# Rebalancing of the LayerNorm-1 to up-projection window across PE, ScalarE and VectorE, with a new last-half evacuation order and a retuned output tail

A Trainium2 kernel in raw Bass, reviewed for correctness before it was run.

## The reference

~~~python
import jax, jax.numpy as jnp
from jax import lax
import numpy as np
D_MODEL = 2048
BATCH = 1
SEQ = 512
DEPTH = 1
W_CONV = D_MODEL // 2
CONV_GROUPS = 8
W_MLSTM = D_MODEL - W_CONV
N_HEADS_M = 4
HEAD_DIM_M = W_MLSTM // N_HEADS_M
CONV_WIDTH = 3
CHUNK = 64
D_FF = 5632
LN_EPS = 1e-5
HEAD_NORM_EPS = 1e-6
N_IN = 3 * W_CONV + 4 * W_MLSTM + 2 * N_HEADS_M
kernel_name = "hybrid_shortconv_mlstm_convffn_deepnorm"
def causal_dwconv(u, w, b=None):
    s = u.shape[1]
    up = jnp.pad(u, ((0, 0), (CONV_WIDTH - 1, 0), (0, 0)))
    y = w[0] * up[:, 0:s]
    for j in range(1, CONV_WIDTH):
        y = y + w[j] * up[:, j:j + s]
    return y if b is None else y + b
def layer_norm(x, g, b):
    xf = x.astype(jnp.float32)
    mu = jnp.mean(xf, axis=-1, keepdims=True)
    var = jnp.mean(jnp.square(xf - mu), axis=-1, keepdims=True)
    y = (xf - mu) * lax.rsqrt(var + LN_EPS) * g.astype(jnp.float32) + b.astype(jnp.float32)
    return y.astype(x.dtype)
def head_layer_norm(h, g):
    mu = jnp.mean(h, axis=-1, keepdims=True)
    var = jnp.mean(jnp.square(h - mu), axis=-1, keepdims=True)
    return (h - mu) * lax.rsqrt(var + HEAD_NORM_EPS) * g.astype(jnp.float32)
def mlstm_chunkwise(q, k, v, i_pre, f_pre):
    f32 = jnp.float32
    bsz, s, nh, dh = q.shape
    nc = s // CHUNK
    def to_chunks(t):
        return t.astype(f32).reshape(bsz, nc, CHUNK, nh, dh).transpose(1, 0, 3, 2, 4)
    def gate_chunks(t):
        return t.astype(f32).reshape(bsz, nc, CHUNK, nh).transpose(1, 0, 3, 2)
    qc = to_chunks(q) * (dh ** -0.5)
    kc = to_chunks(k)
    vc = to_chunks(v)
    ic = gate_chunks(i_pre)
    lfc = gate_chunks(jax.nn.log_sigmoid(f_pre.astype(f32)))
    causal = jnp.tril(jnp.ones((CHUNK, CHUNK), dtype=bool))
    def step(carry, xs):
        c_state, n_state, m_state = carry
        qb, kb, vb, ib, lfb = xs
        bcum = jnp.cumsum(lfb, axis=-1)
        g_tot = bcum[..., -1]
        log_d = bcum[..., :, None] - bcum[..., None, :] + ib[..., None, :]
        log_d = jnp.where(causal, log_d, -jnp.inf)
        inter_log = bcum + m_state[..., None]
        m_t = jnp.maximum(inter_log, jnp.max(log_d, axis=-1))
        d_w = jnp.exp(log_d - m_t[..., None])
        scores = jnp.einsum('bhtd,bhsd->bhts', qb, kb) * d_w
        inter_w = jnp.exp(inter_log - m_t)
        num = (jnp.einsum('bhts,bhse->bhte', scores, vb)
               + inter_w[..., None] * jnp.einsum('bhtd,bhde->bhte', qb, c_state))
        den = jnp.sum(scores, axis=-1) + inter_w * jnp.einsum('bhtd,bhd->bht', qb, n_state)
        h = num / jnp.maximum(jnp.abs(den), jnp.exp(-m_t))[..., None]
        w_log = g_tot[..., None] - bcum + ib
        m_new = jnp.maximum(g_tot + m_state, jnp.max(w_log, axis=-1))
        w = jnp.exp(w_log - m_new[..., None])
        decay = jnp.exp(g_tot + m_state - m_new)
        c_new = decay[..., None, None] * c_state + jnp.einsum('bhs,bhsd,bhse->bhde', w, kb, vb)
        n_new = decay[..., None] * n_state + jnp.einsum('bhs,bhsd->bhd', w, kb)
        return (c_new, n_new, m_new), h
    init = (jnp.zeros((bsz, nh, dh, dh), f32),
            jnp.zeros((bsz, nh, dh), f32),
            jnp.zeros((bsz, nh), f32))
    _, h = lax.scan(step, init, (qc, kc, vc, ic, lfc))
    return h.transpose(1, 0, 3, 2, 4).reshape(bsz, s, nh, dh)
def hybrid_mixer(x, w_in, b_gates, w_sc_conv, mh_gain, w_out):
    bsz, s, _ = x.shape
    proj = jnp.einsum('bsd,dn->bsn', x, w_in)
    splits = [W_CONV, 2 * W_CONV, 3 * W_CONV,
              3 * W_CONV + W_MLSTM, 3 * W_CONV + 2 * W_MLSTM,
              3 * W_CONV + 3 * W_MLSTM, 3 * W_CONV + 4 * W_MLSTM]
    c_b, c_c, c_h, q, k, v, o, gates = jnp.split(proj, splits, axis=-1)
    y_conv = c_b * causal_dwconv(c_c * c_h, w_sc_conv)
    gates = gates + b_gates
    i_pre, f_pre = gates[..., :N_HEADS_M], gates[..., N_HEADS_M:]
    hd = (bsz, s, N_HEADS_M, HEAD_DIM_M)
    h = mlstm_chunkwise(q.reshape(hd), k.reshape(hd), v.reshape(hd), i_pre, f_pre)
    h = head_layer_norm(h, mh_gain.reshape(N_HEADS_M, HEAD_DIM_M))
    h = jax.nn.sigmoid(o.astype(jnp.float32)).reshape(hd) * h
    y_mlstm = h.reshape(bsz, s, W_MLSTM).astype(x.dtype)
    y = jnp.concatenate([y_conv, y_mlstm], axis=-1)
    return jnp.einsum('bsd,de->bse', y, w_out)
def conv_ffn(x, w_up, w_ffn_conv, b_ffn_conv, w_down):
    hid = jnp.einsum('bsd,df->bsf', x, w_up)
    hid = causal_dwconv(hid, w_ffn_conv, b_ffn_conv)
    val, gate = hid[..., :D_FF], hid[..., D_FF:]
    return jnp.einsum('bsf,fd->bsd', jax.nn.silu(gate) * val, w_down)
def setup_inputs(seed: int = 0) -> dict:
    key = jax.random.key(seed)
    ks = jax.random.split(key, 16)
    beta = (8 * DEPTH) ** -0.25
    nrm = jax.random.normal
    x = nrm(ks[0], (BATCH, SEQ, D_MODEL), jnp.float32)
    col_scale = jnp.ones((N_IN,), jnp.float32)
    col_scale = col_scale.at[2 * W_CONV:3 * W_CONV].set(beta)
    col_scale = col_scale.at[3 * W_CONV + 2 * W_MLSTM:3 * W_CONV + 3 * W_MLSTM].set(beta)
    w_in = nrm(ks[1], (DEPTH, D_MODEL, N_IN), jnp.float32) * (D_MODEL ** -0.5) * col_scale
    b_i = 0.1 * nrm(ks[2], (DEPTH, N_HEADS_M), jnp.float32)
    b_f = jnp.linspace(3.0, 6.0, N_HEADS_M, dtype=jnp.float32) + 0.1 * nrm(ks[3], (DEPTH, N_HEADS_M), jnp.float32)
    b_gates = jnp.concatenate([b_i, b_f], axis=-1)
    w_sc_conv = nrm(ks[4], (DEPTH, CONV_WIDTH, W_CONV), jnp.float32) * (CONV_WIDTH ** -0.5)
    mh_gain = 1.0 + 0.02 * nrm(ks[5], (DEPTH, W_MLSTM), jnp.float32)
    w_out = nrm(ks[6], (DEPTH, D_MODEL, D_MODEL), jnp.float32) * (D_MODEL ** -0.5) * beta
    ln1_g = 1.0 + 0.02 * nrm(ks[7], (DEPTH, D_MODEL), jnp.float32)
    ln1_b = 0.02 * nrm(ks[8], (DEPTH, D_MODEL), jnp.float32)
    w_up = nrm(ks[9], (DEPTH, D_MODEL, 2 * D_FF), jnp.float32) * (D_MODEL ** -0.5)
    w_ffn_conv = nrm(ks[10], (DEPTH, CONV_WIDTH, 2 * D_FF), jnp.float32) * (CONV_WIDTH ** -0.5)
    b_ffn_conv = 0.02 * nrm(ks[11], (DEPTH, 2 * D_FF), jnp.float32)
    w_down = nrm(ks[12], (DEPTH, D_FF, D_MODEL), jnp.float32) * (D_FF ** -0.5) * beta
    ln2_g = 1.0 + 0.02 * nrm(ks[13], (DEPTH, D_MODEL), jnp.float32)
    ln2_b = 0.02 * nrm(ks[14], (DEPTH, D_MODEL), jnp.float32)
    return {"x": x, "w_in": w_in, "b_gates": b_gates, "w_sc_conv": w_sc_conv,
            "mh_gain": mh_gain, "w_out": w_out, "ln1_g": ln1_g, "ln1_b": ln1_b,
            "w_up": w_up, "w_ffn_conv": w_ffn_conv, "b_ffn_conv": b_ffn_conv,
            "w_down": w_down, "ln2_g": ln2_g, "ln2_b": ln2_b}
def reference(x, w_in, b_gates, w_sc_conv, mh_gain, w_out, ln1_g, ln1_b,
              w_up, w_ffn_conv, b_ffn_conv, w_down, ln2_g, ln2_b):
    alpha = (2 * DEPTH) ** 0.25
    for l in range(DEPTH):
        mix = hybrid_mixer(x, w_in[l], b_gates[l], w_sc_conv[l], mh_gain[l], w_out[l])
        x = layer_norm(alpha * x + mix, ln1_g[l], ln1_b[l])
        ff = conv_ffn(x, w_up[l], w_ffn_conv[l], b_ffn_conv[l], w_down[l])
        x = layer_norm(alpha * x + ff, ln2_g[l], ln2_b[l])
    return x
_drawn_inputs = setup_inputs
def setup_inputs(seed=0):
    import zlib
    import numpy as np
    out = dict(_drawn_inputs(seed))
    spreads = {}
    factors = {'mh_gain': 21.367,
     'ln1_g': 2.709,
     'ln1_b': 2.721,
     'b_ffn_conv': 6.774,
     'ln2_g': 7.7,
     'ln2_b': 7.74}
    for name, (base, spread) in spreads.items():
        noise = np.random.default_rng([zlib.crc32(name.encode()), seed]).standard_normal(out[name].shape)
        drawn = base * np.exp(spread * noise) if base else spread * noise
        out[name] = __import__('jax').numpy.asarray(drawn.astype(out[name].dtype))
    for name, factor in factors.items():
        out[name] = (out[name] * factor).astype(out[name].dtype)
    return out
~~~

## The kernel before

This version passed the check below.

Parts that the change does not touch are left out, as marked.

~~~python
from contextlib import ExitStack
import concourse.bass as bass
from concourse import mybir
F32 = mybir.dt.float32
F32R = mybir.dt.float32r
ALU = mybir.AluOpType
ACT = mybir.ActivationFunctionType
P = 128
SEQ, D, W_CONV, W_ML, D_FF = 512, 2048, 1024, 1024, 5632
HEADS = 4
HD = W_ML // HEADS
TW = 2048
KD = D // P
NS = SEQ // P
ALPHA = 2.0 ** 0.25
LN_EPS, HEAD_EPS = 1e-5, 1e-6
Q_SCALE = float(HD) ** -0.5
RAW, SPLIT = 3, 2
FCH = 4
GROUPS = D_FF // P // FCH
BODY = 3 * FCH
TAIL = [1152, 1152, 1152, 1472]
FINISH_AT = [3, 4, 6, 7]
LAST_DOWN = [(0, 2), (1, 2), (0, 3), (1, 3), (2, 2), (2, 3), (3, 2), (3, 3)]
MIX = []
for _pair in range(HEADS // 2):
    MIX += [("v", _pair, q) for q in range(4)] + [("o", _pair, q) for q in range(4)]
    if _pair == 0:
        MIX += [("gates",)]
    MIX += [("qk", 2 * _pair + s, j) for s in range(2) for j in range(4)]
MIX += [("conv", c, j) for c in range(W_CONV // P) for j in range(3)]
N_MIX = len(MIX)
N_OUT = 2 * KD
OUT0 = N_MIX
FF0 = N_MIX + N_OUT
GR0 = FF0 + 2
CONV0 = MIX.index(("conv", 0, 0))
GATES = MIX.index(("gates",))
CONV_PEELED = 2
CONV_LOOP0 = CONV0 + 3 * CONV_PEELED
CONV_TURNS = (W_CONV // P - CONV_PEELED) // 2
assert CONV_LOOP0 % RAW == 0 and FF0 % RAW == 2 and FF0 % SPLIT == 1 and BODY % 6 == 0
LAST_QK = {MIX.index(("qk", h, 3)): h for h in range(HEADS)}
def window():
    steps, second = [], 0
    for m in range(0, 2 * KD, 2):
        half, k = m // KD, m % KD
        ahead = [m, m + 2, m + 4] if k == 0 else [m + 4]
        steps += [("turn", a) for a in ahead if a < KD * (half + 1)]
        steps += [(0, m), (0, m + 1)]
        for _ in range(SECOND[half][k // 2]):
            steps.append((1, second))
            second += 1
    return steps + [(1, m) for m in range(second, 2 * KD)]
SECOND = [[0, 0, 0, 2, 2, 2, 2, 8], [0, 0, 0, 0, 1, 1, 1, 1]]
WINDOW = window()
B_O, B_S, B_V, B_GATES, B_TURN = 0, 2, 4, 7, 1
X_PARTS = [(0, 1), (1, 2), (2, 4), (4, 8), (8, 12), (12, 16)]
SC_AT = [0, 512, 896, 1152]
SC_W = [SEQ - P * j for j in range(NS)]
SC_ALL = sum(SC_W)
Y_CONV = 4096
G_X0, G_X1, G_T1, G_T2 = Y_CONV, Y_CONV + 768, Y_CONV + 1536, Y_CONV + 2048
HN_AT = Y_CONV + 1792
SC_BUF = Y_CONV + 4096 - SC_ALL
def build(nc, x_t, x_rows, w_mix, w_out, w_up, w_down, b_gates, conv_w, gain, ln1_cols, ffn_conv,
          ln1_rows, ln2_rows, ident_in, head_rows_in, causal_in, out):
    ctx = ExitStack()
    with ctx:
        def sb(name, shape, dt=F32, scope=ctx):
            return scope.enter_context(nc.sbuf_tensor(name, shape, dt))
        def sem(name):
            return ctx.enter_context(nc.semaphore(name))
        raw = sb("raw", [P, RAW, TW])
        w_hi = sb("w_hi", [P, SPLIT, TW], F32R)
# ... lines 76 to 84 left out
        gain_c = sb("gain_c", [P, 8])
        ln1_c = sb("ln1_c", [P, 2, KD])
        fc = sb("fc", [P, 2 * D_FF // P * 4])
        gate_cols = sb("gate_cols", [P, 2, NS, HEADS])
# ... lines 89 to 91 left out
        std = sb("std", [P, NS])
        rstd = sb("rstd", [P, NS])
        nbias = sb("nbias", [P, NS])
        eps = sb("eps", [P, 2])
        uc = sb("uc", [P, 2 + SEQ])
# ... lines 97 to 114 left out
        ps = ctx.enter_context(nc.psum_tensor("ps", [P, 8, 512], F32))
# ... lines 116 to 121 left out
        x_raw = stream[:, :].rearrange("p (k t) -> p k t", k=KD)
        rows = stream[:, :].rearrange("p (c n) -> p c n", c=NS)
        consts_in = sem("consts_in")
        x_in = [sem(f"x_in{i}") for i in range(len(X_PARTS))]
# ... lines 126 to 139 left out
        scores_done, p_raw, p_h, p_l = sem("scores_done"), sem("p_raw"), sem("p_h"), sem("p_l")
        pv_done, norm_step, head_read = sem("pv_done"), sem("norm_step"), sem("head_read")
        head_var, head_std, y_ready = sem("head_var"), sem("head_std"), sem("y_ready")
        y_turned, ym_h, ym_l = sem("y_turned"), sem("ym_h"), sem("ym_l")
        conv_c, conv_u, conv_step, conv_y = sem("conv_c"), sem("conv_u"), sem("conv_step"), sem("conv_y")
        yc_h, yc_l = sem("yc_h"), sem("yc_l")
        z_ready, ln_step, ln_var, ln_std, zn_ready = sem("z_ready"), sem("ln_step"), sem("ln_var"), sem("ln_std"), sem("zn_ready")
        out_first = sem("out_first")
        x1_turned, x1_full_act, x1_full_dve = sem("x1_turned"), sem("x1_full_act"), sem("x1_full_dve")
        x1_h, x1_lo_pool, x1_lo_dve = sem("x1_h"), sem("x1_lo_pool"), sem("x1_lo_dve")
        rstd_step = sem("rstd_step")
        pool_step, res_ready = sem("pool_step"), sem("res_ready")
        ff_step, ff_conv, silu_done, prod_ready = sem("ff_step"), sem("ff_conv"), sem("silu_done"), sem("prod_ready")
        h_h, h_l, down_done, down_free = sem("h_h"), sem("h_l"), sem("down_done"), sem("down_free")
        tail_bias, tail_normed, tail_step = sem("tail_bias"), sem("tail_normed"), sem("tail_step")
        gained, out_dve, out_pool, stored = sem("gained"), sem("out_dve"), sem("out_pool"), sem("stored")
        def x1_piece(m):
            return x1_full[:, m % 8 // 2, m % 2 * 256:m % 2 * 256 + 256]
        def wait_x1_lo(eng, m):
            if m < KD or m % 2 == 0:
                eng.wait_ge(x1_lo_pool, m + 1 if m < KD else KD + (m - KD) // 2 + 1)
            else:
                eng.wait_ge(x1_lo_dve, (m - KD) // 2 + 1)
        def down_bank(c, q, last):
            return c if last and q == 3 else B_V + c
        def x1_bank(m):
            return 2 + m // 2 % 3 if m < KD else 2 + (m - KD) // 2 % 6
        block = ctx.enter_context(nc.Block())
        def conv_terms(eng, dst, src, pars, step, count):
            eng.tensor_scalar(dst[:, :], src[:, :], pars[2], pars[3], ALU.mult, ALU.add).then_inc(step, 1)
            for lag in (1, 2):
                eng.wait_ge(step, count + lag)
                last = eng.scalar_tensor_tensor(dst[:, lag:SEQ], src[:, 0:SEQ - lag], pars[2 - lag],
                                                dst[:, lag:SEQ], ALU.mult, ALU.add)
                if lag == 1:
                    last.then_inc(step, 1)
            return last
        @block.sync
        def _(sp):
            def load(src, n, s):
                if not (isinstance(n, int) and n < RAW):
                    sp.wait_ge(tile_lo, n - RAW + 1)
                sp.dma_start(raw[:, s % RAW, :], src).then_inc(raw_in[s % RAW], 16)
# ... lines 183 to 201 left out
            with sp.Fori(0, CONV_TURNS) as i:
                for j in range(6):
                    load(w_mix[bass.ds(i * 6 + (CONV_LOOP0 + j), 1)].rearrange("o p n -> (o p) n"),
                         i * 6 + (CONV_LOOP0 + j), CONV_LOOP0 + j)
            for i in range(N_OUT):
                k = i % KD
                r = W_CONV + k * P if k < 8 else (k - 8) * P
                load(w_out[r:r + P, :], OUT0 + i, OUT0 + i)
            load(w_up[0], FF0, FF0)
            load(w_up[1], FF0 + 1, FF0 + 1)
            def group(i, last):
                for j in range(6 if last else 8):
# ... lines 214 to 225 left out
            for c in range(NS):
                sp.wait_ge(out_dve, c + 1)
                sp.dma_start(out[c * P:(c + 1) * P, 0:TAIL[c]], rows[:, c, 0:TAIL[c]]).then_inc(stored, 16)
                sp.wait_ge(out_pool, c + 1)
                sp.dma_start(out[c * P:(c + 1) * P, TAIL[c]:D], rows[:, c, TAIL[c]:D]).then_inc(stored, 16)
            sp.wait_ge(stored, 32 * NS)
        @block.gpsimd
        def _(pool):
# ... lines 234 to 238 left out
            for dst, src in ((ident[:, :], ident_in), (causal[:, :], causal_in), (bg[:, :], b_gates),
                             (head_rows[:, :, :], head_rows_in), (cw[:, :, :], conv_w), (gain_c[:, :], gain),
                             (ln1_c[:, :, :], ln1_cols), (fc[:, :], ffn_conv)):
                pool.dma_start(dst, src).then_inc(consts_in, 16)
            pool.wait_ge(y_turned, 8)
            pool.dma_start(rows[:, 0:2, :], x_rows[0:2].rearrange("c p n -> p c n")).then_inc(res_in[0], 16)
            pool.wait_ge(yc_l, 8)
            pool.dma_start(rows[:, 2:4, :], x_rows[2:4].rearrange("c p n -> p c n")).then_inc(res_in[1], 16)
            pool.wait_ge(tile_done, FF0)
            for r in range(2):
                pool.dma_start(ln_rows[:, r, :], ln1_rows[r].partition_broadcast(P)).then_inc(ln1_in, 16)
# ... lines 250 to 257 left out
            for c in range(NS):
                pool.tensor_tensor(rows[:, c, :], rows[:, c, :], ln_rows[:, 0, :], ALU.mult).then_inc(pool_step, 1)
                pool.wait_ge(pool_step, c + 2)
                pool.tensor_tensor(rows[:, c, :], rows[:, c, :], ln_rows[:, 1, :], ALU.add).then_inc(res_ready, 1)
            pool.wait_ge(ln2_in, 32)
            for c in range(NS):
                part = rows[:, c, TAIL[c]:D]
                pool.wait_ge(tail_normed, c + 1)
                pool.tensor_tensor(part, part, ln_rows[:, 0, TAIL[c]:D], ALU.mult).then_inc(tail_step, 1)
                pool.wait_ge(tail_step, c + 1)
                pool.tensor_tensor(part, part, ln_rows[:, 1, TAIL[c]:D], ALU.add).then_inc(out_pool, 1)
        @block.scalar
        def _(act):
            def split(n, s, third):
                act.wait_ge(raw_in[s % RAW], third * 16 + (16 if s % RAW else 0))
                if not (isinstance(n, int) and n < SPLIT):
# ... lines 274 to 285 left out
            def mix_work(n):
                kind = MIX[n]
                h = LAST_QK.get(n)
                if n == GATES:
                    act.wait_ge(gate_dve, 5)
                    act.activation(g_x1[:, 256:768], g_x1[:, 256:768], ACT.Exp, scale=-1.0).then_inc(gate_act, 1)
                    act.wait_ge(gate_act, 1)
                    act.activation(g_x1[:, 256:768], g_x1[:, 256:768], ACT.Ln, bias=1.0).then_inc(gate_act, 1)
                if kind[0] == "v" and kind[2] == 3:
                    act.wait_ge(tile_done, n + 1)
# ... lines 296 to 309 left out
                if n == GATES + 3:
                    act.wait_ge(gate_dve, 28)
                    act.activation(g_t2, g_t2, ACT.Exp, scale=-1.0).then_inc(gate_act, 1)
                if h is not None:
                    act.wait_ge(decay_arg, h + 1)
                    act.activation(sc, sc, ACT.Exp, scale=-1.0).then_inc(decay_exp, 1)
                if n - 1 in LAST_QK:
                    h = LAST_QK[n - 1]
# ... lines 318 to 321 left out
                if n - 2 in LAST_QK:
                    act.wait_ge(head_var, LAST_QK[n - 2] + 1)
                    act.activation(std[:, :], mv[:, :, 1], ACT.Sqrt, bias=eps[:, 0:1]).then_inc(head_std, 1)
            def conv_work(chunk, part):
                if part == 0:
                    act.wait_ge(tile_done, chunk * 3 + (CONV0 + 1))
                    if not isinstance(chunk, int) or chunk > 0:
                        act.wait_ge(conv_u, chunk)
                    act.activation(ux[:, :], ps[:, B_V, :], ACT.Copy).then_inc(conv_c, 1)
            def turn_y(m):
                act.wait_ge(y_turned, m + 1)
                act.activation(ym_hi[:, m, :], ps[:, m % 4, :], ACT.Copy, scale=gain_c[:, m:m + 1]).then_inc(ym_h, 1)
            act.wait_ge(pads, 5)
            act.activation(std[:, 0:1], eps[:, 0:1], ACT.Copy)
# ... lines 336 to 345 left out
            for k in range(4, 8):
                split_x(k)
            split(1, 1, 0)
            act.wait_ge(consts_in, 16 * 8)
            for n in range(CONV_LOOP0):
                if n < 2:
                    for k in range(8 + 4 * n, 12 + 4 * n):
                        split_x(k)
                split(n + 2, n + 2, (n + 2) // 3)
                if n >= CONV0:
                    if n - 1 in LAST_QK or n - 2 in LAST_QK:
                        mix_work(n)
                    conv_work(*MIX[n][1:])
# ... lines 359 to 366 left out
            with act.Fori(0, CONV_TURNS) as i:
                for j in range(6):
                    split(i * 6 + (CONV_LOOP0 + j + 2), CONV_LOOP0 + j + 2, i * 2 + (CONV_LOOP0 + j + 2) // 3)
                    conv_work(i * 2 + (CONV_PEELED + j // 3), j % 3)
            def ln_sqrt(done, first, last):
                act.wait_ge(ln_var, done)
                act.activation(std[:, first:last], mv[:, first:last, 1], ACT.Sqrt, bias=eps[:, 1:2]).then_inc(ln_std, 1)
            for i in range(N_OUT - 1):
                n = OUT0 + i + 2
                split(n, n, n // 3)
                if i == KD + 1:
                    ln_sqrt(1, 0, 2)
                if i < 8:
                    act.wait_ge(tile_done, OUT0)
                    act.wait_ge(conv_y, 8)
                    act.activation(act_hi[:, :, i, :], y_cv[:, i, :].rearrange("p (a t) -> p a t", a=2),
                                   ACT.Copy).then_inc(yc_h, 1)
            def x1_full_piece(m):
                act.wait_ge(x1_turned, m // 2 + 1)
                if m >= 8:
                    wait_x1_lo(act, m - 8)
                act.activation(x1_piece(m), ps[:, x1_bank(m), m % 2 * 256:m % 2 * 256 + 256], ACT.Identity,
                               bias=ln1_c[:, 1, m:m + 1], scale=ln1_c[:, 0, m:m + 1]).then_inc(x1_full_act, 1)
            def x1_hi_piece(m):
                if m < KD:
                    act.wait_ge(x1_full_act, m + 1)
                else:
                    act.wait_ge(x1_full_dve, m - KD + 1)
                act.activation(act_hi[:, m // KD, m % KD, :], x1_piece(m), ACT.Copy).then_inc(x1_h, 1)
            split(FF0 + 1, FF0 + 1, (FF0 + 1) // 3)
            for m in range(KD + 1):
                if m < KD:
                    x1_full_piece(m)
                if m:
                    x1_hi_piece(m - 1)
                if m == 10:
                    ln_sqrt(2, 2, 4)
            for m in range(KD, 2 * KD):
                x1_hi_piece(m)
            def hidden(i, pair):
                act.wait_ge(ff_conv, i * 8 + (2 * pair + 2))
                act.activation(f_silu[:, :], f_gate[:, :], ACT.Silu).then_inc(silu_done, 1)
                act.wait_ge(prod_ready, i * 4 + (pair + 1))
                if pair == 0:
                    act.wait_ge(tile_done, i * BODY + GR0)
                act.activation(h_hi[:, pair, :], f_prod[:, :], ACT.Copy).then_inc(h_h, 1)
            def group(i, last):
                hidden(i, 0)
                for j in range(BODY - 2 * last):
                    if not (last and j >= BODY - 4):
                        s = GR0 + j + 2
                        split(i * BODY + s, s, i * 4 + s // 3)
                    if j < 6 and j % 2:
                        hidden(i, j // 2 + 1)
            split(GR0, GR0, GR0 // 3)
            split(GR0 + 1, GR0 + 1, (GR0 + 1) // 3)
            with act.Fori(0, GROUPS - 1) as i:
                group(i, False)
            group(GROUPS - 1, True)
            for c in range(NS + 1):
                if c < NS:
                    ln_sqrt(3 + c, c, c + 1)
                if c:
                    act.wait_ge(tail_bias, c)
                    part = rows[:, c - 1, TAIL[c - 1]:D]
                    act.activation(part, part, ACT.Identity,
                                   bias=nbias[:, c - 1:c], scale=rstd[:, c - 1:c]).then_inc(tail_normed, 1)
        @block.vector
        def _(dve):
            def split(n, s):
                dve.wait_ge(tile_hi, n + 1)
                dve.tensor_tensor(w_lo[:, s % SPLIT, :], raw[:, s % RAW, :], w_hi[:, s % SPLIT, :].bitcast(F32),
                                  ALU.subtract).then_inc(tile_lo, 1)
            def split_first(q):
                dve.wait_ge(first_hi, q + 1)
                at = slice(512 * q, 512 * q + 512)
                dve.tensor_tensor(w_lo[:, 0, at], raw[:, 0, at], w_hi[:, 0, at].bitcast(F32), ALU.subtract).then_inc(first_lo, 1)
            def split_x(k):
                dve.wait_ge(x_hi, k + 1)
                dve.tensor_tensor(act_lo[:, :, k, :], x_raw[:, k, :].rearrange("p (a t) -> p a t", a=2),
                                  act_hi[:, :, k, :].bitcast(F32), ALU.subtract).then_inc(x_lo, 1)
            def doubling(first, last, op, count):
                for s in range(first, last):
                    src, dst = (g_x0, g_x1) if s % 2 == 0 else (g_x1, g_x0)
                    dve.wait_ge(gate_dve, count + s - first)
# ... lines 452 to 474 left out
            def norm_heads(h):
# ... lines 476 to 496 left out
                dve.wait_ge(head_std, h + 1)
                dve.reciprocal(rstd[:, :], std[:, :]).then_inc(norm_step, 1)
                dve.wait_ge(norm_step, t + 9)
                for c in range(NS):
                    dve.tensor_scalar(hn[:, c, :], hn[:, c, :], mv[:, c, 0:1], rstd[:, c:c + 1], ALU.subtract,
                                      ALU.mult).then_inc(norm_step, 1)
                for c in range(NS):
# ... lines 504 to 542 left out
            def mix_work_b(n):
# ... lines 544 to 566 left out
                if n - 2 in LAST_QK:
                    norm_heads(LAST_QK[n - 2])
            def conv_work(chunk, part):
                if part == 1:
                    dve.wait_ge(tile_done, chunk * 3 + (CONV0 + 2))
                    dve.wait_ge(conv_c, chunk + 1)
# ... lines 573 to 576 left out
                    for lag in (1, 2):
                        dve.wait_ge(conv_step, chunk * 3 + lag)
                        dve.scalar_tensor_tensor(ut[:, :], uc[:, 2 - lag:2 - lag + SEQ], w[:, 2 - lag:3 - lag], ut[:, :],
                                                 ALU.mult, ALU.add).then_inc(conv_step, 1)
                if part == 2:
                    dve.wait_ge(tile_done, chunk * 3 + (CONV0 + 3))
                    dve.wait_ge(conv_step, chunk * 3 + 3)
# ... lines 584 to 600 left out
            for k in range(4, 8):
                split_x(k)
            split(1, 1)
            for n in range(CONV_LOOP0):
                if n < 2:
                    for k in range(8 + 4 * n, 12 + 4 * n):
                        split_x(k)
                if n < CONV0 or n - 1 in LAST_QK:
                    mix_work(n)
                split(n + 2, n + 2)
                mix_work_b(n)
                if n >= CONV0:
# ... lines 613 to 621 left out
            with dve.Fori(0, CONV_TURNS) as i:
                for j in range(6):
                    if j % 3 == 1:
                        split(i * 6 + (CONV_LOOP0 + j + 2), CONV_LOOP0 + j + 2)
                    conv_work(i * 2 + (CONV_PEELED + j // 3), j % 3)
                    if j % 3 != 1:
                        split(i * 6 + (CONV_LOOP0 + j + 2), CONV_LOOP0 + j + 2)
            def ln_stats(c):
                for q in range(4):
                    dve.bn_stats(bstat[:, c, q, :], rows[:, c, 512 * q:512 * q + 512]).then_inc(ln_step, 1)
                dve.wait_ge(ln_step, 4 * (c + 1))
                last = dve.bn_aggr(mv[:, c, :], bstat[:, c, :, :].rearrange("p a b -> p (a b)"))
                if c % 2:
                    last.then_inc(ln_var, 1)
            def ln_norm(c):
                if c % 2 == 0:
                    dve.wait_ge(ln_std, c // 2 + 1)
                    dve.reciprocal(rstd[:, c:c + 2], std[:, c:c + 2]).then_inc(rstd_step, 1)
                    dve.wait_ge(rstd_step, c // 2 + 1)
                dve.tensor_scalar(rows[:, c, :], rows[:, c, :], mv[:, c, 0:1], rstd[:, c:c + 1], ALU.subtract,
                                  ALU.mult).then_inc(zn_ready, 1)
            for i in range(N_OUT):
                n = OUT0 + i + 2
                if i < N_OUT - 1 and i != KD - 1:
                    split(n, n)
                if i < 8:
                    dve.wait_ge(yc_h, i + 1)
                    dve.tensor_tensor(act_lo[:, :, i, :], y_cv[:, i, :].rearrange("p (a t) -> p a t", a=2),
                                      act_hi[:, :, i, :].bitcast(F32), ALU.subtract).then_inc(yc_l, 1)
                if i % KD == KD - 1:
                    half = i // KD
                    dve.wait_ge(res_in[half], 16)
                    for b in range(8):
                        if b == 0 and half:
                            dve.wait_ge(out_first, 1)
                        if b == 4 * half:
                            dve.wait_ge(tile_done, OUT0 + i + 1)
                        if b == 4 and half:
                            dve.wait_ge(z_ready, 12)
                            ln_stats(2)
                        x = rows[:, 2 * half + b // 4, 512 * (b % 4):512 * (b % 4) + 512]
                        dve.scalar_tensor_tensor(x, x, ALPHA, ps[:, b, :], ALU.mult, ALU.add).then_inc(z_ready, 1)
                        if b == 3 and half == 0:
                            split(n, n)
                if i in (KD, KD + 1):
                    dve.wait_ge(z_ready, 8)
                    ln_stats(i - KD)
                if i in (KD + 2, KD + 3):
                    ln_norm(i - KD - 2)
            dve.wait_ge(z_ready, 16)
            split(FF0 + 1, FF0 + 1)
            ln_stats(3)
            ln_norm(2)
            ln_norm(3)
            for k in range(KD + 2):
                m = KD + k
                if k < KD:
                    dve.wait_ge(x1_turned, m // 2 + 1)
                    wait_x1_lo(dve, m - 8)
                    dve.tensor_scalar(x1_piece(m), ps[:, x1_bank(m), m % 2 * 256:m % 2 * 256 + 256], ln1_c[:, 0, k:k + 1],
                                      ln1_c[:, 1, k:k + 1], ALU.mult, ALU.add).then_inc(x1_full_dve, 1)
                if k >= 2 and k % 2:
                    dve.wait_ge(x1_h, m - 1)
                    dve.tensor_tensor(act_lo[:, 1, k - 2, :], x1_piece(m - 2), act_hi[:, 1, k - 2, :].bitcast(F32),
                                      ALU.subtract).then_inc(x1_lo_dve, 1)
            def up_work(i, t, static):
                dst = f_gate if t % 2 else f_val
                if static:
                    c = (8 * i + t) * 4
                    pars = [fc[:, c + r:c + r + 1] for r in range(4)]
                else:
                    pars = [fc[:, bass.ds(i * 32 + (4 * t + r), 1)] for r in range(4)]
                up = i * 8 + t
                if t % 2:
                    if not static or i or t > 1:
                        dve.wait_ge(silu_done, i * 4 + t // 2)
                elif not static or i or t:
                    dve.wait_ge(prod_ready, i * 4 + t // 2)
                last = conv_terms(dve, dst, ps[:, t % 2, :], pars, ff_step, up * 2)
                last.then_inc(ff_conv, 1)
            def hidden(i, pair):
                dve.wait_ge(silu_done, i * 4 + (pair + 1))
                dve.wait_ge(ff_conv, i * 8 + (2 * pair + 1))
                if not (isinstance(i, int) and i == 0 and pair == 0):
                    dve.wait_ge(h_h, i * 4 + pair)
                dve.tensor_tensor(f_prod[:, :], f_silu[:, :], f_val[:, :], ALU.mult).then_inc(prod_ready, 1)
# ... lines 708 to 711 left out
            def finish(c):
                part = rows[:, c, 0:TAIL[c]]
                dve.wait_ge(ln_std, 3 + c)
                dve.reciprocal(rstd[:, c:c + 1], std[:, c:c + 1]).then_inc(rstd_step, 1)
                dve.wait_ge(rstd_step, 3 + c)
                dve.scalar_tensor_tensor(nbias[:, c:c + 1], mv[:, c, 0:1], -1.0, rstd[:, c:c + 1], ALU.mult,
                                         ALU.mult).then_inc(tail_bias, 1)
                dve.wait_ge(ln2_in, 32)
                dve.scalar_tensor_tensor(part, part, mv[:, c, 0:1], ln_rows[:, 0, 0:TAIL[c]], ALU.subtract,
                                         ALU.mult).then_inc(gained, 1)
                dve.wait_ge(gained, c + 1)
                dve.scalar_tensor_tensor(part, part, rstd[:, c:c + 1], ln_rows[:, 1, 0:TAIL[c]], ALU.mult,
                                         ALU.add).then_inc(out_dve, 1)
            def down_add(c, q, added, last):
                x = rows[:, c, 512 * q:512 * q + 512]
                dve.tensor_tensor(x, x, ps[:, down_bank(c, q, last), :], ALU.add).then_inc(down_free, 1)
                if last:
                    dve.wait_ge(down_free, added)
                    dve.bn_stats(bstat[:, c, q, :], x).then_inc(ln_step, 1)
            def group(i, last):
                hidden(i, 0)
                for j in range((BODY - 4) if last else BODY):
                    up = (j + 2) % 8
                    is_up = j < (6 if last else 8)
                    if is_up:
                        dve.wait_ge(tile_done, i * BODY + (GR0 + 1 + j))
                        up_work(i if j < 6 else i + 1, up, last)
                        if not (last and j == 5):
                            split(i * BODY + (GR0 + 2 + j), GR0 + j + 2)
                    if j < 6 and j % 2:
                        hidden(i, j // 2 + 1)
                    if last and j == 5:
                        split(i * BODY + (GR0 + 2 + j), GR0 + j + 2)
                    if not is_up:
                        q = j - (6 if last else 8)
                        if q == 0:
                            dve.wait_ge(res_ready, NS)
                        for c in range(NS):
# ... lines 750 to 753 left out
                            down_add(c, q, i * 16 + NS + 4 * q + c + 1, last)
                        split(i * BODY + (GR0 + 2 + j), GR0 + j + 2)
                if last:
                    for n, (c, q) in enumerate(LAST_DOWN):
                        dve.wait_ge(down_done, i * 12 + 6 + n + 1)
                        down_add(c, q, i * 16 + NS + 8 + n + 1, last)
# ... lines 760 to 764 left out
            dve.sem_inc(down_free, NS)
            dve.wait_ge(tile_done, FF0 + 1)
            up_work(0, 0, True)
            split(GR0, GR0)
            dve.wait_ge(tile_done, FF0 + 2)
            up_work(0, 1, True)
            split(GR0 + 1, GR0 + 1)
# ... lines 772 to 775 left out
        def _(pe):
# ... lines 777 to 850 left out
            def turn_y(m):
# ... lines 852 to 859 left out
                last.then_inc(y_turned, 1)
            def conv_tile(n, s, chunk, part):
                if isinstance(chunk, int) and chunk == 0:
                    pe.wait_ge(qk_l, 13 + part)
                else:
                    pe.wait_ge((conv_c, conv_u, conv_y)[part], chunk)
                by_features(n, s, B_V + part)
            for n in range(CONV_LOOP0):
                kind = MIX[n]
# ... lines 869 to 873 left out
                elif kind[0] == "o":
                    if kind[2] == 0 and kind[1]:
                        pe.wait_ge(head_read, 2 * NS * kind[1])
                    by_positions(n, B_O, kind[2])
# ... lines 878 to 902 left out
            with pe.Fori(0, CONV_TURNS) as i:
                for j in range(6):
                    conv_tile(i * 6 + (CONV_LOOP0 + j), CONV_LOOP0 + j, i * 2 + (CONV_PEELED + j // 3), j % 3)
            for i in range(N_OUT):
                n, half, k = OUT0 + i, i // KD, i % KD
                pe.wait_ge(tile_lo, n + 1)
                if i == 0:
# ... lines 910 to 912 left out
                for b in range(8):
                    if i == KD:
                        pe.wait_ge(z_ready, b + 1)
                    if i == 0 and 0 <= b - B_V < 3:
                        pe.wait_ge((conv_c, conv_u, conv_y)[b - B_V], 8)
                    c = 2 * half + b // 4
                    y = (ym_hi[:, k, P * c:P * c + P], ym_lo[:, k, P * c:P * c + P]) if k < 8 else acts_block(k - 8, c)
                    last = mm3(ps[:, b, :], y, w_tile(n, 512 * (b % 4), 512 * (b % 4) + 512), k == 0, k == KD - 1)
                    if i == N_OUT - 1 and b == 3:
                        last.then_inc(out_first, 1)
                last.then_inc(tile_done, 1)
            for what, m in WINDOW:
                half, k = m // KD, m % KD
                if what == "turn":
                    if m == 0:
                        pe.wait_ge(zn_ready, 2)
                    if m == KD:
                        pe.wait_ge(zn_ready, 4)
                        pe.wait_ge(x1_full_act, KD)
                        pe.wait_ge(z_ready, 16)
                    if m < 6:
                        pe.wait_ge(z_ready, 8 + x1_bank(m) + 1)
                    elif half == 0:
                        pe.wait_ge(x1_full_act, m - 4)
                    elif k >= 12:
                        pe.wait_ge(x1_full_dve, k - 10)
                    for kk in range(2):
                        for c in range(2):
                            last = pe.transpose(ps[:, x1_bank(m), 256 * kk + P * c:256 * kk + P * c + P],
                                                rows[:, 2 * half + c, P * (k + kk):P * (k + kk) + P], ident[:, :])
                    last.then_inc(x1_turned, 1)
                else:
                    if m == 0:
                        pe.wait_ge(tile_lo, FF0 + what + 1)
                        pe.wait_ge(z_ready, 8 + what + 1)
                    wait_x1_lo(pe, m)
                    last = mm3(ps[:, what, 256 * half:256 * half + 256], w_tile(FF0 + what, P * k, P * k + P),
                               (act_hi[:, half, k, :], act_lo[:, half, k, :]), k == 0, k == KD - 1)
                    if m == 2 * KD - 1:
                        last.then_inc(tile_done, 1)
            def down_product(s, c, f, b):
                return mm3(ps[:, b, :], (h_hi[:, f, P * c:P * c + P], h_lo[:, f, P * c:P * c + P]),
                           w_tile(s, 512 * f, 512 * f + 512), f == 0, f == FCH - 1)
            def group(i, last_group):
                ups = 6 if last_group else 8
                for j in range(ups):
                    n = i * BODY + (GR0 + j)
                    pe.wait_ge(ff_conv, i * 8 + (j + 1))
                    by_features(n, GR0 + j, j % 2)
                for q in range(2 if last_group else 4):
                    j = ups + q
                    pe.wait_ge(tile_lo, i * BODY + (GR0 + j + 1))
                    if q == 0:
                        pe.wait_ge(h_l, i * 4 + (3 if last_group else 4))
                    order = [(c, f) for c in range(NS) for f in range(FCH)]
                    if last_group and q == 0:
                        order = [(c, f) for c in range(NS) for f in range(FCH - 1)] + [(c, FCH - 1) for c in range(NS)]
                    for c, f in order:
                        if f == 0:
                            pe.wait_ge(down_free, i * 16 + (4 * q + c + 1))
                        if f == FCH - 1 and q == 0 and last_group:
                            pe.wait_ge(h_l, i * 4 + 4)
                        last = down_product(GR0 + j, c, f, B_V + c)
# ... lines 976 to 990 left out
_SHAPES = [("x_t", (KD, P, SEQ)), ("x_rows", (NS, P, D)), ("w_mix", (N_MIX, P, TW)), ("w_out", (D, D)),
# ... lines 992 to 995 left out
def kernel(**inputs):
# ... lines 997 to 1001 left out
    def by_feature_tile(w):
        return w.reshape(KD, P, P).transpose(1, 0, 2).reshape(P, TW)
    def by_position_tile(w):
        return w.reshape(4, P, 512).transpose(1, 0, 2).reshape(P, TW)
    w_in = a["w_in"][0]
    at = {"b": 0, "c": W_CONV, "h": 2 * W_CONV, "q": 3 * W_CONV, "k": 3 * W_CONV + W_ML,
          "v": 3 * W_CONV + 2 * W_ML, "o": 3 * W_CONV + 3 * W_ML, "g": 3 * W_CONV + 4 * W_ML}
    mix = np.zeros((N_MIX, P, TW), f32)
    for n, kind in enumerate(MIX):
        if kind[0] == "gates":
            w = np.zeros((D, P), f32)
# ... lines 1013 to 1047 left out
    for name, shape in _SHAPES:
        given[name] = np.ascontiguousarray(arrays[name])
        assert given[name].shape == shape, name
        args.append(nc.dram_tensor(name, shape, F32, kind="ExternalInput").ap())
    out = nc.dram_tensor("out", (SEQ, D), F32, kind="ExternalOutput").ap()
# ... lines 1053 to 1056 left out
~~~

## The change

The change shortens two serial stretches of the kernel. Around the first LayerNorm it evacuates banks 2 and 3 first, so that the x1 transposes can start earlier. It moves every third second-half x1 piece from VectorE to ScalarE, and it holds back some second-tile matmuls to fill the gap while second-half pieces are prepared. At the end it gives ScalarE and GpSimd a larger share of the final normalisation and lets ScalarE finish each row block before the next square root.

~~~diff
--- before.py
+++ after.py
@@ -18,9 +18,9 @@
 RAW, SPLIT = 3, 2
 FCH = 4
 GROUPS = D_FF // P // FCH
 BODY = 3 * FCH
-TAIL = [1152, 1152, 1152, 1472]
+TAIL = [896, 896, 1024, 1472]
 FINISH_AT = [3, 4, 6, 7]
 LAST_DOWN = [(0, 2), (1, 2), (0, 3), (1, 3), (2, 2), (2, 3), (3, 2), (3, 3)]
 MIX = []
 for _pair in range(HEADS // 2):
@@ -46,15 +46,19 @@
     for m in range(0, 2 * KD, 2):
         half, k = m // KD, m % KD
         ahead = [m, m + 2, m + 4] if k == 0 else [m + 4]
         steps += [("turn", a) for a in ahead if a < KD * (half + 1)]
+        if m == KD:
+            steps += [(1, second + a) for a in range(4)]
+            second += 4
         steps += [(0, m), (0, m + 1)]
         for _ in range(SECOND[half][k // 2]):
             steps.append((1, second))
             second += 1
     return steps + [(1, m) for m in range(second, 2 * KD)]
-SECOND = [[0, 0, 0, 2, 2, 2, 2, 8], [0, 0, 0, 0, 1, 1, 1, 1]]
+SECOND = [[0, 0, 0, 1, 1, 1, 1, 3], [0] * 8]
 WINDOW = window()
+LAST_OUT = [2, 3, 0, 1, 4, 5, 6, 7]
 B_O, B_S, B_V, B_GATES, B_TURN = 0, 2, 4, 7, 1
 X_PARTS = [(0, 1), (1, 2), (2, 4), (4, 8), (8, 12), (12, 16)]
 SC_AT = [0, 512, 896, 1152]
 SC_W = [SEQ - P * j for j in range(NS)]
@@ -154,8 +158,14 @@
         tail_bias, tail_normed, tail_step = sem("tail_bias"), sem("tail_normed"), sem("tail_step")
         gained, out_dve, out_pool, stored = sem("gained"), sem("out_dve"), sem("out_pool"), sem("stored")
         def x1_piece(m):
             return x1_full[:, m % 8 // 2, m % 2 * 256:m % 2 * 256 + 256]
+        def full_on_act(m):
+            return m < KD or m % 3 == 0
+        def wait_x1_full(eng, m):
+            on_act = full_on_act(m)
+            eng.wait_ge(x1_full_act if on_act else x1_full_dve,
+                        sum(full_on_act(a) == on_act for a in range(m + 1)))
         def wait_x1_lo(eng, m):
             if m < KD or m % 2 == 0:
                 eng.wait_ge(x1_lo_pool, m + 1 if m < KD else KD + (m - KD) // 2 + 1)
             else:
@@ -385,14 +395,11 @@
                 act.wait_ge(x1_turned, m // 2 + 1)
                 if m >= 8:
                     wait_x1_lo(act, m - 8)
                 act.activation(x1_piece(m), ps[:, x1_bank(m), m % 2 * 256:m % 2 * 256 + 256], ACT.Identity,
-                               bias=ln1_c[:, 1, m:m + 1], scale=ln1_c[:, 0, m:m + 1]).then_inc(x1_full_act, 1)
+                               bias=ln1_c[:, 1, m % KD:m % KD + 1], scale=ln1_c[:, 0, m % KD:m % KD + 1]).then_inc(x1_full_act, 1)
             def x1_hi_piece(m):
-                if m < KD:
-                    act.wait_ge(x1_full_act, m + 1)
-                else:
-                    act.wait_ge(x1_full_dve, m - KD + 1)
+                wait_x1_full(act, m)
                 act.activation(act_hi[:, m // KD, m % KD, :], x1_piece(m), ACT.Copy).then_inc(x1_h, 1)
             split(FF0 + 1, FF0 + 1, (FF0 + 1) // 3)
             for m in range(KD + 1):
                 if m < KD:
@@ -401,8 +408,10 @@
                     x1_hi_piece(m - 1)
                 if m == 10:
                     ln_sqrt(2, 2, 4)
             for m in range(KD, 2 * KD):
+                if m + 1 < 2 * KD and full_on_act(m + 1):
+                    x1_full_piece(m + 1)
                 x1_hi_piece(m)
             def hidden(i, pair):
                 act.wait_ge(ff_conv, i * 8 + (2 * pair + 2))
                 act.activation(f_silu[:, :], f_gate[:, :], ACT.Silu).then_inc(silu_done, 1)
@@ -422,16 +431,14 @@
             split(GR0 + 1, GR0 + 1, (GR0 + 1) // 3)
             with act.Fori(0, GROUPS - 1) as i:
                 group(i, False)
             group(GROUPS - 1, True)
-            for c in range(NS + 1):
-                if c < NS:
-                    ln_sqrt(3 + c, c, c + 1)
-                if c:
-                    act.wait_ge(tail_bias, c)
-                    part = rows[:, c - 1, TAIL[c - 1]:D]
-                    act.activation(part, part, ACT.Identity,
-                                   bias=nbias[:, c - 1:c], scale=rstd[:, c - 1:c]).then_inc(tail_normed, 1)
+            for c in range(NS):
+                ln_sqrt(3 + c, c, c + 1)
+                act.wait_ge(tail_bias, c + 1)
+                part = rows[:, c, TAIL[c]:D]
+                act.activation(part, part, ACT.Identity, bias=nbias[:, c:c + 1],
+                               scale=rstd[:, c:c + 1]).then_inc(tail_normed, 1)
         @block.vector
         def _(dve):
             def split(n, s):
                 dve.wait_ge(tile_hi, n + 1)
@@ -641,42 +648,40 @@
                 dve.tensor_scalar(rows[:, c, :], rows[:, c, :], mv[:, c, 0:1], rstd[:, c:c + 1], ALU.subtract,
                                   ALU.mult).then_inc(zn_ready, 1)
             for i in range(N_OUT):
                 n = OUT0 + i + 2
-                if i < N_OUT - 1 and i != KD - 1:
+                if i < N_OUT - 2 and i != KD - 1:
                     split(n, n)
                 if i < 8:
                     dve.wait_ge(yc_h, i + 1)
                     dve.tensor_tensor(act_lo[:, :, i, :], y_cv[:, i, :].rearrange("p (a t) -> p a t", a=2),
                                       act_hi[:, :, i, :].bitcast(F32), ALU.subtract).then_inc(yc_l, 1)
                 if i % KD == KD - 1:
                     half = i // KD
                     dve.wait_ge(res_in[half], 16)
-                    for b in range(8):
-                        if b == 0 and half:
+                    for j, b in enumerate(LAST_OUT if half else range(8)):
+                        if j == 0 and half:
                             dve.wait_ge(out_first, 1)
-                        if b == 4 * half:
+                        if j == 4 * half:
                             dve.wait_ge(tile_done, OUT0 + i + 1)
-                        if b == 4 and half:
-                            dve.wait_ge(z_ready, 12)
-                            ln_stats(2)
                         x = rows[:, 2 * half + b // 4, 512 * (b % 4):512 * (b % 4) + 512]
                         dve.scalar_tensor_tensor(x, x, ALPHA, ps[:, b, :], ALU.mult, ALU.add).then_inc(z_ready, 1)
-                        if b == 3 and half == 0:
-                            split(n, n)
+                        if j == 3:
+                            split(OUT0 + KD + 1 if half == 0 else FF0, OUT0 + KD + 1 if half == 0 else FF0)
                 if i in (KD, KD + 1):
                     dve.wait_ge(z_ready, 8)
                     ln_stats(i - KD)
                 if i in (KD + 2, KD + 3):
                     ln_norm(i - KD - 2)
+            split(FF0 + 1, FF0 + 1)
             dve.wait_ge(z_ready, 16)
-            split(FF0 + 1, FF0 + 1)
+            ln_stats(2)
             ln_stats(3)
             ln_norm(2)
             ln_norm(3)
             for k in range(KD + 2):
                 m = KD + k
-                if k < KD:
+                if k < KD and not full_on_act(m):
                     dve.wait_ge(x1_turned, m // 2 + 1)
                     wait_x1_lo(dve, m - 8)
                     dve.tensor_scalar(x1_piece(m), ps[:, x1_bank(m), m % 2 * 256:m % 2 * 256 + 256], ln1_c[:, 0, k:k + 1],
                                       ln1_c[:, 1, k:k + 1], ALU.mult, ALU.add).then_inc(x1_full_dve, 1)
@@ -930,22 +935,23 @@
                         pe.wait_ge(zn_ready, 4)
                         pe.wait_ge(x1_full_act, KD)
                         pe.wait_ge(z_ready, 16)
                     if m < 6:
-                        pe.wait_ge(z_ready, 8 + x1_bank(m) + 1)
+                        pe.wait_ge(z_ready, 8 + LAST_OUT.index(x1_bank(m)) + 1)
                     elif half == 0:
                         pe.wait_ge(x1_full_act, m - 4)
                     elif k >= 12:
-                        pe.wait_ge(x1_full_dve, k - 10)
+                        wait_x1_full(pe, m - 12)
+                        wait_x1_full(pe, m - 11)
                     for kk in range(2):
                         for c in range(2):
                             last = pe.transpose(ps[:, x1_bank(m), 256 * kk + P * c:256 * kk + P * c + P],
                                                 rows[:, 2 * half + c, P * (k + kk):P * (k + kk) + P], ident[:, :])
                     last.then_inc(x1_turned, 1)
                 else:
                     if m == 0:
                         pe.wait_ge(tile_lo, FF0 + what + 1)
-                        pe.wait_ge(z_ready, 8 + what + 1)
+                        pe.wait_ge(z_ready, 8 + LAST_OUT.index(what) + 1)
                     wait_x1_lo(pe, m)
                     last = mm3(ps[:, what, 256 * half:256 * half + 256], w_tile(FF0 + what, P * k, P * k + P),
                                (act_hi[:, half, k, :], act_lo[:, half, k, :]), k == 0, k == KD - 1)
                     if m == 2 * KD - 1:
~~~

## The check

The check is the build for the chip, then a run in the instruction-level simulator with its race detector on. The run must end, and the outputs must be finite and agree with the reference within bounds. The ways it can end:

A. it passes
B. a data race: two accesses to the same memory (SBUF, PSUM or DRAM) that nothing orders, a PSUM bank conflict among them
C. a semaphore race: a wait that different increments can meet, or an increment or clear that is not ordered with a wait and can change what the wait sees
D. deadlock or hang: instructions wait on each other for ever, whether the build finds the cycle, the simulator stops, or the run times out
E. NaN or inf turns up in an output or on the way
F. wrong values: finite, but they differ from the reference by more than the check allows
G. a read of memory that was never written or still holds another tile's data, or an access out of bounds
H. the build refuses the kernel: no space, an operand or instruction that the hardware rules do not allow, or a check of the builder such as low-precision accumulation
I. the chip stops the program with an error

## The review, before the run

**Evacuation order.** `LAST_OUT = [2, 3, 0, 1, 4, 5, 6, 7]` makes `z_ready` reach 9, 10, 11, 12 for banks 2, 3, 0, 1, then 13 to 16.
- Turns 0, 2 and 4 use banks 2, 3 and 4 and wait for 9, 10 and 13. The products into banks 0 and 1 wait for 11 and 12. All match.
- `out_first` fires after bank 3 of the last tile, so the first four reads are covered. `if j == 4 * half` still gates banks 4 to 7 on `tile_done`.

**Weight splits.** `i < N_OUT - 2` drops tile FF0 (89) at i=30, and the `j == 3` branch at i=31 issues it. FF0+1 follows the loop, so `tile_lo` still rises in tile order. PE needs only tile 88 to finish OUT, and that split happens at i=29. No cycle.

**Window.** `SECOND[0]` sums to 7, the four extra steps issue (1,7) to (1,10), and the return adds (1,11) to (1,31). All 32 steps appear once and in order. Bank 1's half-0 group closes before (1,16) starts a group there. (0,31) still precedes (1,31), so `tile_done` 90 and 91 keep their meaning.

**x1 counts.** ScalarE takes pieces 18, 21, 24, 27 and 30; VectorE takes the other eleven.
- `wait_x1_full` gives 17 on `x1_full_act` for piece 18, and 1, 2 and 3 on `x1_full_dve` for pieces 16, 17 and 19. Turn 28 (bank 2) and turn 30 (bank 3) therefore wait for both earlier readers.
- `x1_full_act >= KD` still means that half 0 is finished, because ScalarE works in order.

**x1_full slots.** Piece m reuses slot m % 8. Piece 24 waits for GpSimd's low part of 16, 27 for VectorE's low part of 19, and 30 for GpSimd's low part of 22. Each ScalarE `x1_full_piece(m + 1)` precedes `x1_hi_piece(m)`. The turns it needs (18, 20, 24, 26, 30) are issued without needing that high part. No deadlock found.

**LayerNorm statistics.** Rows 2 and 3 now both wait for `z_ready` 16. `ln_step` still reaches 12 and then 16, and `ln_var` 2 still follows row 3.

**Tail.** ScalarE now runs `ln_sqrt(3 + c, ...)` and then waits for `tail_bias` c+1. VectorE raises that in `finish(c)`, which needs only `ln_std` 3+c, so there is no cycle. The new `TAIL` values keep the DVE range and the ScalarE/GpSimd range disjoint. SP stores with the same bounds.

**Numerics.** The ScalarE form uses the same scale and bias, with `m % KD` correctly indexing `ln1_c`.

**Least trusted: PSUM sharing in the second half.** `x1_bank(m)` is `2 + (m - KD) // 2 % 6`, so an even piece and the odd piece after it share one bank. `full_on_act` splits by `m % 3`, not by bank:
- bank 3: piece 18 on ScalarE, 19 on VectorE
- bank 4: piece 20 on VectorE, 21 on ScalarE
- bank 6: piece 24 on ScalarE, 25 on VectorE
- bank 7: piece 26 on VectorE, 27 on ScalarE
- bank 3 again: piece 30 on ScalarE, 31 on VectorE

Both members of a pair are released by the same `x1_turned` value, 10 for pieces 18 and 19. Their other waits concern only the `x1_full` slot eight pieces back. ScalarE reads columns 0:256 of bank 3 and VectorE reads 256:512, on all 128 partitions, with neither waiting for the other.

The old code had VectorE read every second-half piece, after all ScalarE reads had been fenced by `x1_full_act >= KD`. The change removes that separation.

The Trainium skill's PSUM page says two different engines on one bank and quadrant collide even when both only read and the columns differ. No bytes are overwritten, so a detector that looks only for a write in the pair would let this through. One that models bank conflicts would report it. Every other suspicion above is closed; this one is not.

A 0.42, B 0.50, C 0.01, D 0.03, E 0.005, F 0.015, G 0.005, H 0.005, I 0.01

Forecast: B

## The result

The version failed with a data race.

~~~text
PsumBankConflict: PSUM bank conflict (core 0): Activation READ(ps) and the earlier DVE READ(ps) both use PSUM bank 3, partitions 0-31, and nothing orders them: the earlier instruction is DVE instruction #417 and engine Activation is only synchronized with DVE instructions through #415. Two engines may not access one 2048-byte PSUM bank within the same 32-partition quadrant at the same time, reads included and whether or not their bytes overlap (here partitions 0-127 on DVE and 0-127 on Activation): the bank is one single-ported RAM per partition and the hardware does not arbitrate. On trn2 the NEFF runs to completion and NRT reports TRAINIUM_NC_ERROR_TYPE_PSUM_COLLISION (NRT_EXEC_COMPLETED_WITH_ERR, code 1004), a colliding read can return corrupted data and a colliding Activation or DVE write is mostly dropped; measured for every pairing of a PE write, an Activation read or write and a DVE read or write in one block, clean across quadrants and across banks. Order the two with a semaphore wait, or put them on different banks. (neuron-cc's scheduler fences such pairs, in a pass concourse does not run; Tile serializes the accesses to each PSUM bank.)
Prior Instruction I-2156 : DVE TensorScalarPtr wait:S[x1_lo_pool]>=12 out=[dt.float32@x1_full_set+768:[[2048, 128], [1, 256]]] in=[dt.float32@ps_set+1792:[[4096, 128], [1, 256]], dt.float32@ln1_c_set+3:[[32, 128], [1, 1]], dt.float32@ln1_c_set+19:[[32, 128], [1, 1]]] op0=AluOpType.mult reverse0=False op1=AluOpType.add reverse1=False apply_transpose=False is_tensor_scalar_addr=False is_scalar_tensor_tensor=False is_tensor_tensor_scan=False negate_second_output=False  update:S[x1_full_dve]++1
Current Instruction I-1091 : ACT Activation wait:S[x1_lo_pool]>=11 out=[dt.float32@x1_full_set+512:[[2048, 128], [1, 256]]] in=[dt.float32@ps_set+1536:[[4096, 128], [1, 256]], dt.float32@ln1_c_set+18:[[32, 128], [1, 1]], dt.float32@ln1_c_set+2:[[32, 128], [1, 1]], 0] func=ActivationFunctionType.Identity  update:S[x1_full_act]++1
~~~

## The repair

A later version passed the same check. Against the failing version:

~~~diff
--- before.py
+++ after.py
@@ -154,19 +154,19 @@
         rstd_step = sem("rstd_step")
         pool_step, res_ready = sem("pool_step"), sem("res_ready")
         ff_step, ff_conv, silu_done, prod_ready = sem("ff_step"), sem("ff_conv"), sem("silu_done"), sem("prod_ready")
         h_h, h_l, down_done, down_free = sem("h_h"), sem("h_l"), sem("down_done"), sem("down_free")
         tail_bias, tail_normed, tail_step = sem("tail_bias"), sem("tail_normed"), sem("tail_step")
         gained, out_dve, out_pool, stored = sem("gained"), sem("out_dve"), sem("out_pool"), sem("stored")
         def x1_piece(m):
             return x1_full[:, m % 8 // 2, m % 2 * 256:m % 2 * 256 + 256]
         def full_on_act(m):
-            return m < KD or m % 3 == 0
+            return m < KD or m // 2 % 3 == 0
         def wait_x1_full(eng, m):
             on_act = full_on_act(m)
             eng.wait_ge(x1_full_act if on_act else x1_full_dve,
                         sum(full_on_act(a) == on_act for a in range(m + 1)))
         def wait_x1_lo(eng, m):
             if m < KD or m % 2 == 0:
                 eng.wait_ge(x1_lo_pool, m + 1 if m < KD else KD + (m - KD) // 2 + 1)
             else:
                 eng.wait_ge(x1_lo_dve, (m - KD) // 2 + 1)
@@ -403,20 +403,21 @@
             split(FF0 + 1, FF0 + 1, (FF0 + 1) // 3)
             for m in range(KD + 1):
                 if m < KD:
                     x1_full_piece(m)
                 if m:
                     x1_hi_piece(m - 1)
                 if m == 10:
                     ln_sqrt(2, 2, 4)
             for m in range(KD, 2 * KD):
-                if m + 1 < 2 * KD and full_on_act(m + 1):
-                    x1_full_piece(m + 1)
+                if m % 2 == 0 and m + 2 < 2 * KD and full_on_act(m + 2):
+                    x1_full_piece(m + 2)
+                    x1_full_piece(m + 3)
                 x1_hi_piece(m)
             def hidden(i, pair):
                 act.wait_ge(ff_conv, i * 8 + (2 * pair + 2))
                 act.activation(f_silu[:, :], f_gate[:, :], ACT.Silu).then_inc(silu_done, 1)
                 act.wait_ge(prod_ready, i * 4 + (pair + 1))
                 if pair == 0:
                     act.wait_ge(tile_done, i * BODY + GR0)
                 act.activation(h_hi[:, pair, :], f_prod[:, :], ACT.Copy).then_inc(h_h, 1)
             def group(i, last):
~~~

## Which parts matter

Each of these was run through the same check:

- only the part of the repair at lines 163 to 163 (from `return m < KD or m % 3 == 0`) of the failing version: passed the check
- only the part of the repair at lines 412 to 413 (from `if m + 1 < 2 * KD and full_on_act(m + 1):`) of the failing version: failed with a data race ("PsumBankConflict: PSUM bank conflict (core 0): DVE READ(ps) and the earlier Activation READ(ps) both use PSUM bank 3, partitions 0-31, and nothing orders them: the earlier instruction is Activation instruction #218 and engine DVE is only synchronized with Activation instructions through #216. Two engines may not access one 2048-byte PSUM bank within the same 32-partition quadrant at the same time, reads included and whether or not their bytes overlap (here partitions 0-127 on Activation and 0-127 on DVE): the bank is one single-ported RAM per partition a")

## Why

The fault is the way the change shares second-half x1 pieces between two engines. `x1_bank(m)` gives `2 + (m - KD) // 2 % 6`, so pieces 2t and 2t+1 lie in the two 256-column halves of one PSUM bank. The changed line `return m < KD or m % 3 == 0` splits by single piece. In five pairs this leaves one half to ScalarE and the other to VectorE: 18/19, 20/21, 24/25, 26/27 and 30/31.

The message names the first such pair. The ScalarE instruction reads `ps_set+1536`, which is column 0 of bank 3. It takes its scale from `ln1_c_set+2` and writes `x1_full_set+512`. That is piece 18. The VectorE instruction reads `ps_set+1792`, which is column 256 of bank 3. It uses `ln1_c_set+3` and writes `x1_full_set+768`. That is piece 19. The waits agree: `S[x1_lo_pool]>=11` and `>=12` come from `wait_x1_lo` of pieces 10 and 11.

Both engines wait for `x1_turned` 10, which the transposes of turn 18 raise. After that nothing orders them.
- ScalarE's loop at m = 16 runs `x1_hi_piece(16)`, which waits for `x1_full_dve` 1, that is for piece 16. At m = 17 it issues `x1_full_piece(18)` before `x1_hi_piece(17)`.
- VectorE issues pieces 16, 17 and 19 in a row. It skips 18, and at k = 3 the subtraction for piece 17 comes only after piece 19.
- Piece 19 is #417, and if the numbering counts no separate waits, piece 16 is #415. This fits the text "only synchronized with DVE instructions through #415".
- On VectorE's side, the waits before piece 19 are on `x1_turned` and `x1_lo_pool`, and neither follows from ScalarE's piece 18.

In the version before, VectorE read every second-half piece. The PE's `x1_full_act >= KD` wait before turn 16 fenced off the ScalarE reads of the first half. The change keeps that wait but lets ScalarE read second-half pieces as well, behind the fence.

The repair is line 163, `m // 2 % 3 == 0`. It assigns whole pairs: ScalarE takes 18/19, 24/25 and 30/31, and VectorE takes the other ten pieces. Each bank then has one reading engine per filling, and the reported rule is about two engines in one bank, not one engine's two reads of disjoint columns. Banks 2 and 3, which are filled a second time by turns 28 and 30, stay guarded by `wait_x1_full(pe, m - 12)` and `wait_x1_full(pe, m - 11)`. Line 163 alone passed the check. It cures the fault rather than silencing the checker, because the concurrent accesses to one bank are gone.

Lines 412 to 413 issue both pieces of a pair together on ScalarE. They are not needed to pass the check: without them the old loop issues piece m+1 before high part m, and that passed. Alone they failed with the same kind of conflict on bank 3. With `m % 3` still in force, that partial version would have ScalarE issue 19, 25 and 31, which VectorE also issues, and neither engine would issue 21 or 27. This last point is from the code; the run stopped at the conflict.

The new evacuation order, the window, the deferred splits and the tail changes are all still present in the version with line 163 alone, which passed. So none of them fails the check once the split goes by whole pairs.

The evidence does not settle whether the other four mixed pairs would each have been reported, since the check stopped at the first. By reading, no wait orders them either. The printed message for the second partial run is cut off and does not show which pieces met.

## On a chip

Yes, if the two reads overlap in time, which nothing in the code prevents, since the same `x1_turned` value releases both. The Trainium skill's PSUM page reports ScalarE and VectorE reads of one bank and quadrant colliding on every execute measured with the two streams overlapping, disjoint columns included, with colliding readers mostly getting wrong data and the run ending with status 1004. This kernel itself was not run on a chip.

## The review in hindsight

The review was right in letter and in place. The deciding step was to set `x1_bank(m)` beside `full_on_act`: the bank goes by `m // 2` and the engine by `m % 3`. Listing the pairs then gave "bank 3: piece 18 on ScalarE, 19 on VectorE", which is the pair the tool named.

One link was asserted rather than traced. The review wrote "Their other waits concern only the `x1_full` slot eight pieces back", which looks only at the waits directly in front of the two reads. ScalarE also carries the `wait_x1_full` of earlier high parts, and such a wait could have ordered the two reads. Walking both loops closes the question: `x1_hi_piece(16)` reaches only `x1_full_dve` 1, `x1_full_piece(18)` precedes `x1_hi_piece(17)`, and VectorE's first `x1_h` wait comes after piece 19. The walk would also have shown that the other mixed pairs are unordered.

The 0.42 on A came from doubt whether the detector models two reads of one bank, not from doubt about the code. The check's description names "a PSUM bank conflict" under B but does not say whether two reads count as one, so some doubt had a basis, though that wording and the PSUM page both pointed to B.

## What to carry to other kernels

When work on PSUM pieces is moved from one engine to another, write the bank index and the engine choice side by side for every piece. If the choice is finer than a bank, two engines can meet in one bank, and on trn2 reads against reads on disjoint columns count. Split such work by whole banks, or put a semaphore wait between the two readers, and in either case check that the next write into the bank waits for its readers. A wait for the producer's semaphore does not order two consumers, so trace each engine's program order up to the access before calling the pair ordered or unordered.
